# A change to a kernel

A Trainium2 kernel in Tile. Each change is traced through the code before it is run; then its result is given, and at the end why.

## The inputs

From the reference program:

~~~python
D_MODEL = 2048
BATCH = 1
SEQ = 256
DEPTH = 1
D_MIX = D_MODEL
D_LRU = D_MIX // 2
D_RET = D_MIX - D_LRU
LRU_BLOCKS = 8
LRU_BLOCK_W = D_LRU // LRU_BLOCKS
CONV_W = 4
LRU_C = 8.0
RET_HEADS = 8
RET_HD = D_RET // RET_HEADS
CHUNK = 128
ROPE_BASE = 10000.0
D_FF = ((8 * D_MODEL + 3 * 256 - 1) // (3 * 256)) * 256
EPS = 1e-6
SPLITS = (D_LRU, 2 * D_LRU, 2 * D_LRU + D_RET, 2 * D_LRU + 2 * D_RET, 2 * D_LRU + 3 * D_RET)
D_IN = 2 * D_LRU + 4 * D_RET
kernel_name = "hymba_rglru_retention_hybrid"
_drawn_inputs = setup_inputs
def setup_inputs(seed: int = 0) -> dict:
    key = jax.random.key(seed)
    ks = jax.random.split(key, 20)
    f32 = jnp.float32
    def nrm(k, shape, scale):
        return jax.random.normal(k, shape, f32) * scale
    u = jax.random.uniform(ks[8], (DEPTH, D_LRU), f32, 0.9, 0.999)
    s = u ** (1.0 / LRU_C)
    lru_lambda = jnp.log(s) - jnp.log1p(-s)
    return {
        "x": nrm(ks[0], (BATCH, SEQ, D_MODEL), 1.0),
        "ln1_w": 1.0 + nrm(ks[1], (DEPTH, D_MODEL), 0.02),
        "w_in": nrm(ks[2], (DEPTH, D_MODEL, D_IN), D_MODEL ** -0.5),
        "conv_w": nrm(ks[3], (DEPTH, CONV_W, D_LRU), CONV_W ** -0.5),
        "conv_b": nrm(ks[4], (DEPTH, D_LRU), 0.01),
        "gate_a_w": nrm(ks[5], (DEPTH, LRU_BLOCKS, LRU_BLOCK_W, LRU_BLOCK_W), LRU_BLOCK_W ** -0.5),
        "gate_a_b": nrm(ks[6], (DEPTH, D_LRU), 0.01),
        "gate_x_w": nrm(ks[7], (DEPTH, LRU_BLOCKS, LRU_BLOCK_W, LRU_BLOCK_W), LRU_BLOCK_W ** -0.5),
        "gate_x_b": nrm(ks[9], (DEPTH, D_LRU), 0.01),
        "lru_lambda": lru_lambda,
        "ret_gn_w": 1.0 + nrm(ks[10], (DEPTH, D_RET), 0.02),
        "w_out": nrm(ks[11], (DEPTH, D_MIX, D_MODEL), D_MIX ** -0.5),
        "ln2_w": 1.0 + nrm(ks[12], (DEPTH, D_MODEL), 0.02),
        "w_ffn_gate": nrm(ks[13], (DEPTH, D_MODEL, D_FF), D_MODEL ** -0.5),
        "w_ffn_up": nrm(ks[14], (DEPTH, D_MODEL, D_FF), D_MODEL ** -0.5),
        "w_ffn_down": nrm(ks[15], (DEPTH, D_FF, D_MODEL), D_FF ** -0.5),
        "final_norm_w": 1.0 + nrm(ks[16], (D_MODEL,), 0.02),
    }
def setup_inputs(seed=0):
    import zlib
    import numpy as np
    out = dict(_drawn_inputs(seed))
    spreads = {}
    factors = {'ln1_w': 2.929,
     'conv_b': 9.048,
     'gate_a_b': 64.0,
     'gate_x_b': 64.0,
     'ret_gn_w': 6.952,
     'ln2_w': 4.275,
     'final_norm_w': 8.456}
    for name, (base, spread) in spreads.items():
        noise = np.random.default_rng([zlib.crc32(name.encode()), seed]).standard_normal(out[name].shape)
        drawn = base * np.exp(spread * noise) if base else spread * noise
        out[name] = __import__('jax').numpy.asarray(drawn.astype(out[name].dtype))
    for name, factor in factors.items():
        out[name] = (out[name] * factor).astype(out[name].dtype)
    return out
~~~

## The kernel

This version passes the check below. Parts that the changes do not touch are left out, as marked.

~~~python
import math
from contextlib import ExitStack
import concourse.bass as bass
import concourse.tile as tile
from concourse import mybir
from concourse._compat import with_exitstack
F32 = mybir.dt.float32
F32R = mybir.dt.float32r
AF = mybir.ActivationFunctionType
ALU = mybir.AluOpType
PSUM = bass.MemoryType.PSUM
P = 128
D = 2048
S = 256
KT = D // P
DFF = 5632
FT = DFF // P
NLRU = 8
NH = 8
EPS = 1e-6
TINY = 1e-30
C_LN1, C_LN2, C_CW, C_CB, C_BA, C_BX, C_LAM, C_GN = 0, 16, 32, 64, 72, 80, 88, 96
N_SMALL = 104
SUMMED = 2
@with_exitstack
def tile_hymba_layer(ctx: ExitStack, tc: tile.TileContext, A: dict, out: bass.AP):
    nc = tc.nc
    v, act, pool, pe = nc.vector, nc.scalar, nc.gpsimd, nc.tensor
    cpool = ctx.enter_context(tc.tile_pool(name="consts", bufs=1))
    apool = ctx.enter_context(tc.tile_pool(name="acts", bufs=54))
    xpool = ctx.enter_context(tc.tile_pool(name="resid", bufs=10))
    rpool = ctx.enter_context(tc.tile_pool(name="raw", bufs=7))
    wpool = ctx.enter_context(tc.tile_pool(name="split", bufs=4))
    tpool = ctx.enter_context(tc.tile_pool(name="tmp", bufs=8))
    epool = ctx.enter_context(tc.tile_pool(name="conv", bufs=2))
    pmm = ctx.enter_context(tc.tile_pool(name="pmm", bufs=4, space=PSUM))
    paux = ctx.enter_context(tc.tile_pool(name="paux", bufs=4, space=PSUM))
    counter = [0]
    def nm(s):
        counter[0] += 1
        return f"{s}_{counter[0]}"
    def act_tile(name, dt=F32):
        return apool.tile([P, 512], dt, tag="act", name=nm(name))
    def tmp(name):
        return tpool.tile([P, S], F32, tag="tmp", name=nm(name))
    def bank(name):
        return pmm.tile([P, 512], F32, tag="mm", name=nm(name))
    def aux(name):
        return paux.tile([P, 512], F32, tag="aux", name=nm(name))
    xt = []
    for i in range(KT // 2):
        xt.append(xpool.tile([P, 512], F32, tag="xh", name=f"x_{i}"))
    small = cpool.tile([P, N_SMALL], F32, name="small")
    def xs(k):
        return xt[k // 2][:, (k % 2) * S : (k % 2) * S + S]
    ident = cpool.tile([P, P], F32, name="ident")
    ones = cpool.tile([P, P], F32, name="ones")
    eps_t = cpool.tile([P, 1], F32, name="eps_t")
    v.memset(ones, 1.0)
    v.memset(eps_t, EPS)
    warm = cpool.tile([P, 1], F32, name="warm")
    act.activation(out=warm, in_=eps_t, func=AF.Tanh)
    ps_warm = aux("warm")
    for _ in range(9):
        pe.matmul(ps_warm[:, :P], ones, ones, start=True, stop=True)
    def col(c):
        return small[:, c : c + 1]
    def split(dst_h, dst_l, src):
        act.copy(out=dst_h, in_=src)
        v.tensor_tensor(out=dst_l, in0=src, in1=dst_h.bitcast(F32), op=ALU.subtract)
    class Unit:
        def __init__(self, src, pieces=1, before=None, after=None):
            self.src, self.pieces, self.before, self.after = src, pieces, before, after
            self.h, self.l = [], []
        def load(self, j):
            raw = rpool.tile([P, 1024], F32, tag="raw", name=nm("raw"))
            h = wpool.tile([P, 1024], F32R, tag="wh", name=nm("wh"))
            l = wpool.tile([P, 1024], F32R, tag="wl", name=nm("wl"))
            n = 1024 // self.pieces
            for p in range(self.pieces):
                o = p * n
                nc.sync.dma_start(out=raw[:, o : o + n], in_=self.src[:, j * 1024 + o : j * 1024 + o + n])
                if self.before:
                    self.before(j * self.pieces + p)
            for p in range(self.pieces):
                o = p * n
                split(h[:, o : o + n], l[:, o : o + n], raw[:, o : o + n])
                if self.after:
                    self.after(j * self.pieces + p)
            self.h.append(h)
            self.l.append(l)
        def part(self, k, w, c0, cw):
            o = k * w + c0
            j, o = o // 1024, o % 1024
            return self.h[j][:, o : o + cw], self.l[j][:, o : o + cw]
    halfway = []
    program = []
    def mm_fm(ps, wh, wl, hl, first, last):
        pe.matmul(ps, wh, hl, start=first, stop=False)
        pe.matmul(ps[:, :S], wl, hl[:, :S], start=False, stop=last)
    def mm_fm1(ps, wh, wl, hl, first, last):
        pe.matmul(ps, wh, hl[:, :S], start=first, stop=False)
        pe.matmul(ps, wh, hl[:, S:], start=False, stop=False)
        pe.matmul(ps, wl, hl[:, :S], start=False, stop=last)
    def mm_tm(ps, hl, t, wh, wl, first, last):
        if isinstance(hl, tuple):
            h, l, o = hl
            ah, al = h[:, o + t * P : o + t * P + P], l[:, o + t * P : o + t * P + P]
        else:
            ah, al = hl[:, t * P : t * P + P], hl[:, S + t * P : S + t * P + P]
        pe.matmul(ps, ah, wh, start=first, stop=False)
        pe.matmul(ps, ah, wl, start=False, stop=False)
        pe.matmul(ps, al, wh, start=False, stop=last)
    def halves(ps, dst):
        act.copy(out=dst, in_=ps[:, S : 2 * S])
        v.tensor_tensor(out=dst, in0=ps[:, :S], in1=dst, op=ALU.add)
    def fm_tile(unit, acts, order, post, one=False, room=bank):
        def run():
            ps = room("fm")
            for n, k in enumerate(order):
                if n == 8 and halfway:
                    halfway.pop()()
                wh, wl = unit.part(k, P, 0, P)
                if one:
                    mm_fm1(ps[:, :S], wh, wl, acts[k], n == 0, n == len(order) - 1)
                else:
                    mm_fm(ps, wh, wl, acts[k], n == 0, n == len(order) - 1)
            post(ps)
        program.append(([unit], run))
    def tm_block(units, acts, post, together=1, split=()):
        pieces = [(0, 0, 512)] + [(1, c0, cw) for c0, cw in split or [(0, 512)]]
        ps = {}
        def mm(unit, i, k, piece):
            t, c0, cw = piece
            wh, wl = unit.part(k, 512, c0, cw)
            first, last = i == 0 and k == 0, i == len(units) - 1 and k == 3
            mm_tm(ps[piece][:, c0 : c0 + cw], acts(4 * i + k), t, wh, wl, first, last)
        def chunk(first, group):
            def run():
                if first == 0:
                    for piece in pieces:
                        ps[piece] = bank("tm")
                its = [(unit, first + n, k) for n, unit in enumerate(group) for k in range(4)]
                if first + len(group) < len(units):
                    for it in its:
                        for piece in pieces:
                            mm(*it, piece)
                    return
                for piece in pieces:
                    for it in its:
                        mm(*it, piece)
                    t, c0, cw = piece
                    post(t, ps[piece], c0, cw)
            return run
        n = len(units) - together
        for i in range(n):
            program.append(([units[i]], chunk(i, [units[i]])))
        program.append((units[n:], chunk(n, units[n:])))
    later = []
    def defer(steps, f):
        later.append([steps, f])
    def tick():
        due = []
        for e in later:
            e[0] -= 1
        due = [e for e in later if e[0] <= 0]
        for e in due:
            later.remove(e)
        for e in due:
            e[1]()
    def rsqrt_small(dst, var, scale, n):
        t0 = cpool.tile([P, n], F32, name=nm("rs0"))
        t1 = cpool.tile([P, n], F32, name=nm("rs1"))
        act.activation(out=t1, in_=var, func=AF.Sqrt, scale=scale, bias=eps_t)
        v.tensor_scalar(out=t0, in0=var, scalar1=scale, scalar2=EPS, op0=ALU.mult, op1=ALU.add)
        v.reciprocal(out=t1, in_=t1)
        v.tensor_tensor(out=t0, in0=t0, in1=t1, op=ALU.mult)
        v.tensor_tensor(out=t0, in0=t0, in1=t1, op=ALU.mult)
        v.tensor_scalar(out=t0, in0=t0, scalar1=-0.5, scalar2=1.5, op0=ALU.mult, op1=ALU.add)
        v.tensor_tensor(out=dst, in0=t0, in1=t1, op=ALU.mult)
    def rms_scale(sumsq, r_tok, r_bc, then=None):
        ps = aux("rms")
# ... lines 183 to 190 left out
        def spread():
            ps2 = aux("rmsb")
            pe.matmul(ps2[:, :S], ones, dg, start=True, stop=True)
            act.copy(out=r_bc, in_=ps2[:, :S])
            if then:
                then()
        halfway.append(spread)
    r1_tok = cpool.tile([P, 2], F32, name="r1_tok")
    r1 = cpool.tile([P, S], F32, name="r1")
    r2_tok = cpool.tile([P, 2], F32, name="r2_tok")
    sumsq = cpool.tile([P, 512], F32, name="sumsq")
# ... lines 202 to 219 left out
    c2 = cpool.tile([P, NLRU], F32, name="c2")
# ... lines 221 to 225 left out
    def pair(lst, n, name):
        if lst[n // 2] is None:
            lst[n // 2] = act_tile(name)
        return lst[n // 2][:, (n % 2) * S : (n % 2) * S + S]
    def load_gates():
        for i in range(4):
            raw = act_tile("gw")
            nc.sync.dma_start(out=raw, in_=A["gates"][i])
            gw[i] = (act_tile("gh", F32R), act_tile("gl", F32R))
            split(gw[i][0], gw[i][1], raw)
    def lru_decay():
        lam = small[:, C_LAM : C_LAM + NLRU]
        n8 = [P, NLRU]
        al, e, q, s, p = (cpool.tile(n8, F32, name=nm("lam")) for _ in range(5))
# ... lines 240 to 244 left out
        for _ in range(3):
# ... lines 246 to 257 left out
    def lru_in(n, ps):
        xe = epool.tile([P, 260], F32, tag="xe", name=nm("xe"))
        pool.memset(xe[:, 0:3], 0.0)
        v.tensor_tensor(out=xe[:, 3 : 3 + S], in0=ps[:, :S], in1=r1, op=ALU.mult)
        c = pair(xc, n, "xc")
        act.activation(out=c, in_=xe[:, 0:S], func=AF.Identity, scale=col(C_CW + n), bias=col(C_CB + n))
        for tap in range(1, 4):
            v.scalar_tensor_tensor(
                out=c, in0=xe[:, tap : tap + S], scalar=col(C_CW + 8 * tap + n), in1=c, op0=ALU.mult, op1=ALU.add
            )
        xcs[n] = act_tile("xcs", F32R)
        split(xcs[n][:, :S], xcs[n][:, S:], c)
    def lru_gate(n):
        c = pair(xc, n, "xc")
        ps = aux("gate")
# ... lines 273 to 283 left out
    def lru_roots():
        for i in range(4):
            root[i] = act_tile("root")
            act.activation(out=root[i], in_=tt[i], func=AF.Sqrt)
    def lru_scan(n):
        t, s = pair(tt, n, "tt"), pair(root, n, "root")
        p, a, b = tmp("p"), tmp("a"), tmp("b")
        v.scalar_tensor_tensor(out=p, in0=t, scalar=1.0, in1=s, op0=ALU.add, op1=ALU.mult)
        v.reciprocal(out=p, in_=p)
        v.scalar_tensor_tensor(out=a, in0=t, scalar=1.0, in1=s, op0=ALU.subtract, op1=ALU.mult)
        v.scalar_tensor_tensor(out=a, in0=a, scalar=-1.0, in1=p, op0=ALU.mult, op1=ALU.mult)
        act.activation(out=b, in_=s, func=AF.Square)
        v.tensor_tensor(out=b, in0=b, in1=t, op=ALU.add)
        v.tensor_tensor(out=b, in0=b, in1=p, op=ALU.mult)
        v.tensor_tensor(out=b, in0=b, in1=pair(iu, n, "iu"), op=ALU.mult)
        v.tensor_tensor_scan(out=pair(hs, n, "hs"), data0=a, data1=b, initial=0.0, op0=ALU.mult, op1=ALU.add)
    y = [None] * KT
    def lru_out(n, ps):
        g, q = tmp("g"), tmp("q")
        v.tensor_tensor(out=g, in0=ps[:, :S], in1=r1, op=ALU.mult)
        act.activation(out=q, in_=g, func=AF.Square, scale=math.sqrt(0.044715))
        v.scalar_tensor_tensor(out=q, in0=q, scalar=1.0, in1=g, op0=ALU.add, op1=ALU.mult)
        act.activation(out=q, in_=q, func=AF.Tanh, scale=math.sqrt(2.0 / math.pi))
        v.scalar_tensor_tensor(out=g, in0=q, scalar=1.0, in1=g, op0=ALU.add, op1=ALU.mult)
        v.scalar_tensor_tensor(out=g, in0=g, scalar=0.5, in1=pair(hs, n, "hs"), op0=ALU.mult, op1=ALU.mult)
        hl = act_tile("y", F32R)
        split(hl[:, :S], hl[:, S:], g)
        y[n] = hl
    trig = [None]
    cr = cpool.tile([P, S], F32, name="cr")
    sr = cpool.tile([P, S], F32, name="sr")
# ... lines 315 to 319 left out
    def load_ret():
        for h in range(NH):
            decay[h] = act_tile("decay")
            pool.dma_start(out=decay[h][:, :384], in_=A["decay"][h])
    def rope_tables():
        pool.tensor_tensor(out=cr, in0=trig[0][:, :S], in1=r1, op=ALU.mult)
        pool.tensor_tensor(out=sr, in0=trig[0][:, S:], in1=r1, op=ALU.mult)
    half = {}
# ... lines 328 to 330 left out
        half[(which, j, e)] = t
# ... lines 332 to 344 left out
    def v_out(c, t, ps):
        vv[2 * t + c] = act_tile("v")
        act.activation(out=vv[2 * t + c], in_=ps, func=AF.Copy, scale=r1_tok[:, t : t + 1])
    def rg_out(c, t, ps):
        g, s = act_tile("rg"), act_tile("sg")
        act.activation(out=g, in_=ps, func=AF.Copy, scale=r1_tok[:, t : t + 1])
        act.activation(out=s, in_=g, func=AF.Tanh, scale=0.5)
        v.scalar_tensor_tensor(out=s, in0=s, scalar=1.0, in1=g, op0=ALU.add, op1=ALU.mult)
        sg[2 * t + c] = s
    def head(h):
        cs = slice(S * (h % 2), S * (h % 2) + S)
        q, k = qk[("q", h // 2)][:, cs], qk[("k", h // 2)][:, cs]
        ps = aux("sc")
        pe.matmul(ps[:, 0:S], k[:, 0:P], q, start=True, stop=True)
        pe.matmul(ps[:, S : S + P], k[:, P:S], q[:, P:S], start=True, stop=True)
        sc = act_tile("sc")
        v.tensor_tensor(out=sc[:, :384], in0=ps[:, :384], in1=decay[h][:, :384], op=ALU.mult)
        def pv():
            c, o = h // 4, (h % 4) * P
            po = aux("pv")
            v0, v1 = vv[c][:, o : o + P], vv[2 + c][:, o : o + P]
            pe.matmul(po[:, 0:P], sc[:, 0:P], v0, start=True, stop=True)
            pe.matmul(po[:, P : 2 * P], sc[:, P : 2 * P], v0, start=True, stop=False)
            pe.matmul(po[:, P : 2 * P], sc[:, 2 * P : 3 * P], v1, start=False, stop=True)
            for t in range(2):
                if oo[2 * t + c] is None:
                    oo[2 * t + c] = act_tile("o")
                act.copy(out=oo[2 * t + c][:, o : o + P], in_=po[:, t * P : t * P + P])
        defer(1, pv)
    mv = cpool.tile([P, 16, 2], F32, name="mv")
    gr = cpool.tile([P, 16], F32, name="gr")
    gnh = cpool.tile([P, NH], F32, name="gnh")
    def group_norm():
        for t in range(2):
            for h in range(NH):
                o = oo[2 * t + h // 4][:, (h % 4) * P : (h % 4) * P + P]
                st = epool.tile([P, 6], F32, tag="st", name=nm("st"))
                v.bn_stats(out=st, in_=o)
                v.bn_aggr(out=mv[:, 8 * t + h, :], in_=st)
        rsqrt_small(gr, mv[:, :, 1], 1.0, 16)
        v.tensor_scalar(out=gnh, in0=small[:, C_GN : C_GN + NH], scalar1=0.5, scalar2=None, op0=ALU.mult)
    def group_norm_apply(i):
        t, c = i % 2, i // 2
        for h in range(4 * c, 4 * c + 4):
            o = oo[2 * t + c][:, (h % 4) * P : (h % 4) * P + P]
            n = 8 * t + h
            pool.tensor_scalar(
                out=o, in0=o, scalar1=mv[:, n, 0:1], scalar2=gr[:, n : n + 1], op0=ALU.subtract, op1=ALU.mult
            )
        o = oo[2 * t + c]
        pool.tensor_tensor(out=o, in0=o, in1=sg[2 * t + c], op=ALU.mult)
    def ret_y(h):
        ps = aux("yt")
        for t in range(2):
            o = oo[2 * t + h // 4][:, (h % 4) * P : (h % 4) * P + P]
            pe.transpose(ps[:, t * P : t * P + P], o, ident)
        hl = act_tile("y", F32R)
        g = gnh[:, h : h + 1]
        act.activation(out=hl[:, :S], in_=ps[:, :S], func=AF.Copy, scale=g)
        v.scalar_tensor_tensor(
            out=hl[:, S:], in0=ps[:, :S], scalar=g, in1=hl[:, :S].bitcast(F32), op0=ALU.mult, op1=ALU.subtract
        )
        y[NLRU + h] = hl
    hh = [None] * (KT // 2)
    hf = [None]
    class Left:
        names = ("a11", "a21", "a12", "a22", "s1", "s2", "s3", "s4")
        def __init__(self, f, sums):
            self.h, self.l = [act_tile("ah", F32R)], [act_tile("al", F32R)]
            split(self.h[0], self.l[0], f)
            if sums:
                a11, a21, a12, a22 = (f[:, n * P : n * P + P] for n in range(4))
                g = act_tile("s")
                s1, s2, s3, s4 = (g[:, n * P : n * P + P] for n in range(4))
                v.tensor_tensor(out=s1, in0=a22, in1=a21, op=ALU.subtract)
                v.tensor_tensor(out=s2, in0=a11, in1=s1, op=ALU.add)
                v.tensor_tensor(out=s3, in0=a11, in1=a21, op=ALU.subtract)
                v.tensor_tensor(out=s4, in0=a12, in1=s2, op=ALU.subtract)
                self.h.append(act_tile("sh", F32R))
                self.l.append(act_tile("sl", F32R))
                split(self.h[1], self.l[1], g)
        def __getitem__(self, which):
            n = self.names.index(which)
            o = n % 4 * P
            return self.h[n // 4][:, o : o + P], self.l[n // 4][:, o : o + P]
    def out_post(f, ps):
        x = xs(f)
        if f < KT - 2:
            t = act_tile("op")[:, :S]
            halves(ps, t)
            v.tensor_tensor(out=x, in0=x, in1=t, op=ALU.add)
        else:
            v.tensor_tensor(out=x, in0=ps[:, :S], in1=x, op=ALU.add)
        if f % 2 == 0:
            hf[0] = act_tile("hf")
        act.activation(out=hf[0][:, (f % 2) * S : (f % 2) * S + S], in_=x, func=AF.Copy, scale=col(C_LN2 + f))
        if f % 2:
            hh[f // 2] = Left(hf[0], f // 2 < SUMMED)
        sq = sumsq[:, :S] if f == 0 else act_tile("sq")[:, :S]
        act.activation(out=sq, in_=x, func=AF.Square)
        if f:
            v.tensor_tensor(out=sumsq[:, :S], in0=sumsq[:, :S], in1=sq, op=ALU.add)
    r2_half = cpool.tile([P, 2], F32, name="r2_half")
    r2_sq = cpool.tile([P, 2], F32, name="r2_sq")
    def norm2():
        ps = bank("rms")
        for t in range(2):
            pe.matmul(ps[:, 2 * t : 2 * t + 2], sumsq[:, t * P : t * P + P], ones[:, 0:2], start=True, stop=True)
        rsqrt_small(r2_tok, ps[:, 0:4:2], 1.0 / D, 2)
        v.tensor_scalar(out=r2_half, in0=r2_tok, scalar1=0.5, scalar2=None, op0=ALU.mult)
        v.tensor_tensor(out=r2_sq, in0=r2_half, in1=r2_tok, op=ALU.mult)
    htok = {}
    def resid_tok(cb):
        for t in range(2):
            ps = bank("ht")
            for i in range(4):
                pe.transpose(ps[:, i * P : i * P + P], xs(4 * cb + i)[:, t * P : t * P + P], ident)
            htok[(cb, t)] = xpool.tile([P, 512], F32, tag="xh", name=nm("htok"))
            act.copy(out=htok[(cb, t)], in_=ps)
    NB = DFF // 512
    ff = [None] * (FT // 2)
    ffh = [None] * (FT // 2)
    ffl = [None] * (FT // 2)
    class Quad:
        def __init__(self, j, i):
            self.src, self.sums = A["w_gu"][j * (KT // 2) + i], i < SUMMED
            self.parts = {}
        def cut(self, names, raw):
            h, l = (wpool.tile([P, 1024], F32R, tag=g, name=nm(g)) for g in ("wh", "wl"))
            split(h, l, raw)
            for n, name in enumerate(names):
                self.parts[name] = h[:, n * 512 : n * 512 + 512], l[:, n * 512 : n * 512 + 512]
        def load(self, half):
            r = rpool.tile([P, 1024], F32, tag="raw", name=nm("raw"))
            nc.sync.dma_start(out=r, in_=self.src[:, half * 1024 : half * 1024 + 1024])
            if not self.sums:
                self.cut(("b22", "b21") if half else ("b11", "b12"), r)
                return
            if half == 0:
                self.ra = r
                self.parts["b11"] = act_tile("bh", F32R), act_tile("bl", F32R)
                split(*self.parts["b11"], r[:, :512])
                return
            b11, b12, b22, b21 = self.ra[:, :512], self.ra[:, 512:], r[:, :512], r[:, 512:]
            ta, tb = (rpool.tile([P, 1024], F32, tag="raw", name=nm("sum")) for _ in range(2))
            t1, t2, t3, t4 = ta[:, :512], ta[:, 512:], tb[:, :512], tb[:, 512:]
            v.tensor_tensor(out=t1, in0=b11, in1=b12, op=ALU.add)
            v.tensor_tensor(out=t2, in0=t1, in1=b22, op=ALU.add)
            self.cut(("t1", "t2"), ta)
            v.tensor_tensor(out=t3, in0=b12, in1=b22, op=ALU.add)
            v.tensor_tensor(out=t4, in0=t2, in1=b21, op=ALU.add)
            self.cut(("t3", "t4"), tb)
            self.cut(("b22", "b21"), r)
    EIGHT = (
        ("c11", "a11", "b11"), ("c11", "a12", "b21"), ("c21", "a21", "b11"), ("c21", "a22", "b21"),
        ("c12", "a11", "b12"), ("c12", "a12", "b22"), ("c22", "a21", "b12"), ("c22", "a22", "b22"),
    )
    SEVEN = (
        ("p1", "a11", "b11"), ("p5", "s1", "t1"), ("p6", "s2", "t2"), ("p7", "s3", "t3"),
        ("c11", "a12", "b21"), ("c21", "a22", "t4"), ("c12", "s4", "b22"),
    )
    def ffn_block(j):
        quads = [Quad(j, i) for i in range(KT // 2)]
        todo = [(i, p) for i, q in enumerate(quads) for p in (SEVEN if q.sums else EIGHT)]
        firsts, lasts = {}, {}
        for n, (i, (c, _, _)) in enumerate(todo):
            firsts.setdefault(c, n)
            lasts[c] = n
        ps, at = {}, [0]
        post = ffn_post(j, ps)
        def step(i):
            def run():
                while at[0] < len(todo) and todo[at[0]][0] == i:
                    n, (c, a, b) = at[0], todo[at[0]][1]
                    if firsts[c] == n:
                        ps[c] = (bank if c[0] == "p" else aux)(c)
                    (ah, al), (bh, bl) = hh[i][a], quads[i].parts[b]
                    pe.matmul(ps[c], ah, bh, start=firsts[c] == n, stop=False)
                    pe.matmul(ps[c], ah, bl, start=False, stop=False)
                    pe.matmul(ps[c], al, bh, start=False, stop=lasts[c] == n)
                    if lasts[c] == n:
                        post(c)
                    at[0] += 1
                if j == 0 and i == SUMMED:
                    norm2()
                if j == 0 and i > 3:
                    resid_tok(i - 4)
            return run
        for i, q in enumerate(quads):
            program.append(([q], step(i)))
    def ffn_post(j, ps):
        part = {}
        def other(c, name, a, b, op=ALU.subtract):
            part[c] = act_tile(name)
            v.tensor_tensor(out=part[c], in0=a, in1=b, op=op)
        def gated(t):
            g, u, th = part["c21" if t else "c11"], part["c22" if t else "c12"], act_tile("th")
            act.activation(out=th, in_=g, func=AF.Tanh, scale=r2_half[:, t : t + 1])
            v.scalar_tensor_tensor(out=g, in0=th, scalar=1.0, in1=g, op0=ALU.add, op1=ALU.mult)
            v.scalar_tensor_tensor(out=g, in0=u, scalar=r2_sq[:, t : t + 1], in1=g, op0=ALU.mult, op1=ALU.mult)
        def turn(b):
            pt = bank("ft")
            for c in range(2):
                for t, g in enumerate((part["c11"], part["c21"])):
                    o = c * S + t * P
                    pe.transpose(pt[:, o : o + P], g[:, (2 * b + c) * P : (2 * b + c) * P + P], ident)
            ff[2 * j + b] = act_tile("ff")
            act.copy(out=ff[2 * j + b], in_=pt)
        def post(c):
            if c == "p1":
                part["c11"] = act_tile("c11")
                act.copy(out=part["c11"], in_=ps[c])
            elif c == "p7":
                n = act_tile("n")
                v.tensor_tensor(out=n, in0=ps["p6"], in1=part["c11"], op=ALU.subtract)
                other("c12", "c12", n, ps["p5"])
                other("c21", "c21", n, ps["p7"])
                other("c22", "c22", part["c21"], ps["p5"])
            elif c in ("c11", "c12", "c22"):
                v.tensor_tensor(out=part[c], in0=ps[c], in1=part[c], op=ALU.add)
            elif c == "c21":
                v.tensor_tensor(out=part[c], in0=ps[c], in1=part[c], op=ALU.subtract)
            if c == "c12":
                gated(0)
            if c == "c22":
                gated(1)
                defer(3, lambda: turn(0))
                defer(4, lambda: turn(1))
        return post
    def ff_split(p):
        ffh[p], ffl[p] = act_tile("ffh", F32R), act_tile("ffl", F32R)
        split(ffh[p], ffl[p], ff[p])
    fw = [None] * 4
    def load_fw():
        for c in range(4):
            fw[c] = act_tile("fw")
            nc.sync.dma_start(out=fw[c], in_=A["final_norm_w"][c * 512 : c * 512 + 512].partition_broadcast(P))
    ssq = cpool.tile([P, 2, 5], F32, name="ssq")
    pre = cpool.tile([P, 2], F32, name="pre")
    m3 = cpool.tile([P, 2], F32, name="m3")
    r3 = cpool.tile([P, 2], F32, name="r3")
    def down_post(cb, t, ps, c0, cw):
        h = htok[(cb, t)][:, c0 : c0 + cw]
        n = cb + (c0 > 0)
        v.tensor_tensor(out=h, in0=ps[:, c0 : c0 + cw], in1=h, op=ALU.add)
        j = act_tile("junk")
        act.activation(out=j[:, :cw], in_=h, func=AF.Square, accum_out=ssq[:, t, n : n + 1])
        if c0 + cw < 512 or cb < 3:
            pool.tensor_tensor(out=h, in0=h, in1=fw[cb][:, c0 : c0 + cw], op=ALU.mult)
            if (cb, t) == (2, 0):
                act.activation(out=warm, in_=ssq[:, t, n : n + 1], func=AF.Sqrt)
            if n == 2 + t:
                p = pre[:, t : t + 1]
                v.tensor_reduce(out=p, in_=ssq[:, t, : n + 1], axis=mybir.AxisListType.X, op=ALU.add)
                v.tensor_scalar(out=p, in0=p, scalar1=1.0 / D, scalar2=EPS, op0=ALU.mult, op1=ALU.add)
            return
        q, r, w = ssq[:, t, n : n + 1], r3[:, t : t + 1], m3[:, t : t + 1]
        act.activation(out=r, in_=q, func=AF.Sqrt, scale=1.0 / D, bias=pre[:, t : t + 1])
        v.tensor_scalar(out=w, in0=q, scalar1=1.0 / D, scalar2=pre[:, t : t + 1], op0=ALU.mult, op1=ALU.add)
        v.reciprocal(out=r, in_=r)
        v.tensor_scalar(out=w, in0=w, scalar1=-0.5, scalar2=r, op0=ALU.mult, op1=ALU.mult)
        v.tensor_scalar(out=w, in0=w, scalar1=r, scalar2=1.5, op0=ALU.mult, op1=ALU.add)
        v.tensor_scalar(out=r, in0=w, scalar1=r, scalar2=None, op0=ALU.mult)
        rows = out[t * P : t * P + P, :]
        for c in (0, 1, 3, 2):
            z = htok[(c, t)]
            if c == 3:
                v.scalar_tensor_tensor(
                    out=h, in0=h, scalar=r, in1=fw[cb][:, c0 : c0 + cw], op0=ALU.mult, op1=ALU.mult
                )
                if c0:
                    v.tensor_scalar(out=z[:, :c0], in0=z[:, :c0], scalar1=r, scalar2=None, op0=ALU.mult)
            elif c == 2 and t == 0:
                pool.tensor_scalar(out=z, in0=z, scalar1=r, scalar2=None, op0=ALU.mult)
            elif c == 1:
                act.activation(out=z, in_=z, func=AF.Copy, scale=r)
            else:
                v.tensor_scalar(out=z, in0=z, scalar1=r, scalar2=None, op0=ALU.mult)
            (act if c % 2 and t else nc.sync).dma_start(out=rows[:, c * 512 : c * 512 + 512], in_=z)
    def load_x(k):
        if k == 0:
            nc.sync.dma_start(out=small, in_=A["small"])
        if k < 2:
            nc.sync.dma_start(out=xt[0][:, k * S : k * S + S], in_=A["x"][0][:, k * S : k * S + S])
        elif k % 2 == 0:
            nc.sync.dma_start(out=xt[k // 2], in_=A["x"][k // 2])
    g0 = [
        Unit(A["w_lx0"][i], 2, lambda k, i=i: load_x(4 * i + k), lambda k, i=i: make_u(4 * i + k)) for i in range(4)
    ]
    g0_ps = []
    def group0(i):
        def run():
            if i == 0:
                for _ in range(4):
                    g0_ps.append(bank("g0"))
            for k in range(4):
                a = u[4 * i + k]
                for p in range(3):
                    for f in range(4):
                        wh, wl = g0[i].part(k, 512, f * P, P)
                        pe.matmul(
                            g0_ps[f][:, :S], (wh, wh, wl)[p], a[:, S:] if p == 1 else a[:, :S],
                            start=i == 0 and k == 0 and p == 0, stop=i == 3 and k == 3 and p == 2,
                        )
                if i == 3 and k == 2:
                    rms_scale(sumsq[:, :S], r1_tok, r1, then)
            if i == 1:
                nc.sync.dma_start(out=ident, in_=A["ident"])
            if i == 3:
                load_gates()
                trig[0] = act_tile("trig")
                nc.sync.dma_start(out=trig[0], in_=A["trig"])
        def then():
            for n in range(4):
                lru_in(n, g0_ps[n])
                defer(5 + n, lambda n=n: lru_gate(n))
            lru_decay()
        return run
    for i in range(4):
        program.append(([g0[i]], group0(i)))
    for n in range(4, NLRU):
        def post(ps, n=n):
            defer(1, lambda: lru_in(n, ps))
            defer(9, lambda: lru_gate(n))
            if n == NLRU - 1:
                defer(10, lru_roots)
                for m in range(NLRU):
                    defer((12, 15, 18, 20, 22, 24, 26, 28)[m], lambda m=m: lru_scan(m))
        fm_tile(Unit(A["w_lx1"][n - 4]), u, range(KT), post, one=True, room=aux if n < 6 else bank)
    first = [True]
    for which in ("k", "q"):
        for j in range(4):
            for e in range(2):
                def post(ps, which=which, j=j, e=e):
                    if first[0]:
                        rope_tables()
                        first[0] = False
                    if (which, j, e) == ("q", 1, 0):
                        load_ret()
                    qk_half(which, j, e, ps)
                fm_tile(Unit(A["w_" + which][2 * j + e]), u, range(KT), post)
    for c in range(2):
        tm_block([Unit(A["w_v"][4 * c + i]) for i in range(4)], lambda k: u[k], lambda t, ps, c0, cw, c=c: v_out(c, t, ps))
    for c in range(2):
        def post(t, ps, c0, cw, c=c):
            rg_out(c, t, ps)
            if t == 1 and c == 1:
                defer(2, group_norm)
                for i in range(4):
                    defer(2, lambda i=i: group_norm_apply(i))
                for h in range(NH):
                    defer(7 + h // 4, lambda h=h: ret_y(h))
        tm_block([Unit(A["w_rg"][4 * c + i]) for i in range(4)], lambda k: u[k], post)
    head_at = len(program) - 8
    for n in range(NLRU):
        fm_tile(Unit(A["w_lg"][n]), u, range(KT), lambda ps, n=n: lru_out(n, ps), one=True)
    order = list(range(6)) + list(range(NLRU, KT)) + [6, 7]
    for f in range(KT):
        fm_tile(Unit(A["w_out"][f]), y, order, lambda ps, f=f: out_post(f, ps), one=f >= KT - 2)
    for j in range(NB):
        ffn_block(j)
    for cb in range(4):
        if cb == 0:
            program.append(([], load_fw))
        units = [
            Unit(A["w_down"][11 * cb + i], 1, (lambda k, i=i: ff_split(2 * i + k)) if cb == 0 else None)
            for i in range(11)
        ]
        tm_block(
            units, lambda k: (ffh[k // 2], ffl[k // 2], (k % 2) * S),
            lambda t, ps, c0, cw, cb=cb: down_post(cb, t, ps, c0, cw),
            together=2 if cb == 3 else 1, split=[(0, 256), (256, 256)] if cb == 3 else (),
        )
    AHEAD = 3
    loads = [(un, j) for units, _ in program for un in units for j in range(2)]
    done, need = 0, 0
    for step, (units, run) in enumerate(program):
        need += 2 * len(units)
        while done < min(len(loads), need + AHEAD):
            un, j = loads[done]
            un.load(j)
            done += 1
        if head_at <= step < head_at + NH:
            head(step - head_at)
        run()
        tick()
    while later:
        tick()
def _fm(w, np):
    k, n = w.shape
    return w.reshape(k // P, P, n // P, P).transpose(2, 1, 0, 3).reshape(n // P, P, k)
def _tm(w, np):
    k, n = w.shape
    a = w.reshape(k // 512, 4, P, n // 512, 512).transpose(3, 0, 2, 1, 4)
    return a.reshape(n // 512 * (k // 512), P, 2048)
def _quads(left, right, np):
    k, n = left.shape
    a, b = (w.reshape(k // 256, 2, P, n // 512, 512).transpose(3, 0, 1, 2, 4) for w in (left, right))
    q = np.stack([a[:, :, 0], b[:, :, 0], b[:, :, 1], a[:, :, 1]], axis=3)
    return q.reshape(n // 512 * (k // 256), P, 2048)
def _rope_order(np):
    idx = []
    for j in range(NH // 2):
        for e in range(2):
            for h in (2 * j, 2 * j + 1):
                idx.extend(range(h * P + 64 * e, h * P + 64 * e + 64))
    return np.array(idx)
def kernel(**inputs):
    import numpy as np
    import concourse.bacc as bacc
    from concourse.bass_utils import run_bass_kernel_spmd
# ... lines 756 to 760 left out
    def cols(a):
        return a.reshape(-1, P).T
    arrays = {
        "x": g["x"][0].T.reshape(KT // 2, 2, P, S).transpose(0, 2, 1, 3).reshape(KT // 2, P, 512),
        "small": np.concatenate(
            [
                cols(g["ln1_w"][0]), cols(g["ln2_w"][0]), cols(g["conv_w"][0].reshape(-1)), cols(g["conv_b"][0]),
                cols(g["gate_a_b"][0]), cols(g["gate_x_b"][0]), cols(g["lru_lambda"][0]), cols(g["ret_gn_w"][0]),
            ],
            axis=1,
        ),
        "gates": np.stack([g["gate_a_w"][0], g["gate_x_w"][0]], axis=1)
        .reshape(4, 2, 2, P, P).transpose(0, 3, 1, 2, 4).reshape(4, P, 512),
        "w_lx0": _tm(seg[0][:, :512], np),
        "w_lx1": _fm(seg[0][:, 512:], np),
        "w_lg": _fm(seg[1], np),
        "w_q": _fm(seg[2][:, rope], np),
        "w_k": _fm(seg[3][:, rope], np),
        "w_v": _tm(seg[4], np),
        "w_rg": _tm(seg[5], np),
        "w_out": _fm(g["w_out"][0], np),
        "w_gu": _quads(g["w_ffn_gate"][0], g["w_ffn_up"][0], np),
        "w_down": _tm(g["w_ffn_down"][0], np),
        "final_norm_w": g["final_norm_w"],
    }
    pos = np.arange(S, dtype=f32)
    inv = (f32(10000.0) ** (-np.arange(0, P, 2, dtype=f32) / f32(P))).astype(f32)
    ang = (pos[:, None] * inv[None, :]).astype(f32)
    trig = np.concatenate([np.cos(ang).T, np.sin(ang).T], axis=1).astype(f32)
    arrays["trig"] = np.concatenate([trig, trig], axis=0)
    lg = np.log1p(-np.exp2(-5.0 - np.arange(NH, dtype=np.float64)))
    i, j = np.arange(S)[None, :], np.arange(P)[:, None]
    dec = np.where(i >= j, np.exp(lg[:, None, None] * np.maximum(i - j, 0)), 0.0) * P**-0.5
    arrays["decay"] = np.concatenate([dec, dec[:, :, :P]], axis=2).astype(f32)
    arrays["ident"] = np.eye(P, dtype=f32)
    nc = bacc.Bacc("TRN2", target_bir_lowering=False, num_devices=1)
    feed, aps = {}, {}
    for name, a in arrays.items():
        a = np.ascontiguousarray(a)
        feed[f"in_{name}"] = a
        aps[name] = nc.dram_tensor(f"in_{name}", a.shape, mybir.dt.from_np(a.dtype), kind="ExternalInput").ap()
    out = nc.dram_tensor("out", (S, D), F32, kind="ExternalOutput").ap()
    with tile.TileContext(nc, schedule_with_timeline_sim=True) as tc:
        tile_hymba_layer(tc, aps, out)
    r = run_bass_kernel_spmd(nc, [feed], core_ids=[0])
    return r.results[0]["out"].reshape(1, S, D)
~~~

## The check

Each version is built for the chip and then run in the instruction-level simulator with its race detector on. The run must end, and the outputs must be finite and agree with the reference within bounds. A version can fail by a data race, a semaphore race, a deadlock, NaN or inf, wrong values, a read of memory that it has not written, or a refusal by the build. The simulator fills memory that was never written with NaN and refuses most reads of bytes that still belong to an earlier tile. Tile gives a tile its slot at its first write; tiles of one tag take their slots in the order in which the code first writes them, while other ready work may be reordered; a deadlock over slots is found when the kernel is built.

## Change 1, to the kernel above

~~~diff
--- before.py
+++ after.py
@@ -22,17 +22,20 @@
 C_LN1, C_LN2, C_CW, C_CB, C_BA, C_BX, C_LAM, C_GN = 0, 16, 32, 64, 72, 80, 88, 96
 N_SMALL = 104
 SUMMED = 2
+SUMMED_DOWN = 5
 @with_exitstack
 def tile_hymba_layer(ctx: ExitStack, tc: tile.TileContext, A: dict, out: bass.AP):
     nc = tc.nc
     v, act, pool, pe = nc.vector, nc.scalar, nc.gpsimd, nc.tensor
     cpool = ctx.enter_context(tc.tile_pool(name="consts", bufs=1))
-    apool = ctx.enter_context(tc.tile_pool(name="acts", bufs=54))
+    apool = ctx.enter_context(tc.tile_pool(name="acts", bufs=58))
     xpool = ctx.enter_context(tc.tile_pool(name="resid", bufs=10))
-    rpool = ctx.enter_context(tc.tile_pool(name="raw", bufs=7))
+    rpool = ctx.enter_context(tc.tile_pool(name="raw", bufs=5))
     wpool = ctx.enter_context(tc.tile_pool(name="split", bufs=4))
-    tpool = ctx.enter_context(tc.tile_pool(name="tmp", bufs=8))
-    epool = ctx.enter_context(tc.tile_pool(name="conv", bufs=2))
+    early = ctx.enter_context(ExitStack())
+    epool = early.enter_context(tc.tile_pool(name="conv", bufs=2))
+    tpool = early.enter_context(tc.tile_pool(name="tmp", bufs=8))
+    late = []
     pmm = ctx.enter_context(tc.tile_pool(name="pmm", bufs=4, space=PSUM))
     paux = ctx.enter_context(tc.tile_pool(name="paux", bufs=4, space=PSUM))
     counter = [0]
@@ -41,6 +44,8 @@
         return f"{s}_{counter[0]}"
     def act_tile(name, dt=F32):
         return apool.tile([P, 512], dt, tag="act", name=nm(name))
+    def late_tile(name, dt=F32):
+        return late[0].tile([P, 512], dt, tag="late", name=nm(name))
     def tmp(name):
         return tpool.tile([P, S], F32, tag="tmp", name=nm(name))
     def bank(name):
@@ -463,11 +468,9 @@
             act.copy(out=htok[(cb, t)], in_=ps)
     NB = DFF // 512
     ff = [None] * (FT // 2)
-    ffh = [None] * (FT // 2)
-    ffl = [None] * (FT // 2)
     class Quad:
-        def __init__(self, j, i):
-            self.src, self.sums = A["w_gu"][j * (KT // 2) + i], i < SUMMED
+        def __init__(self, src, sums, before=None):
+            self.src, self.sums, self.before = src, sums, before
             self.parts = {}
         def cut(self, names, raw):
             h, l = (wpool.tile([P, 1024], F32R, tag=g, name=nm(g)) for g in ("wh", "wl"))
@@ -477,6 +480,8 @@
         def load(self, half):
             r = rpool.tile([P, 1024], F32, tag="raw", name=nm("raw"))
             nc.sync.dma_start(out=r, in_=self.src[:, half * 1024 : half * 1024 + 1024])
+            if half == 0 and self.before:
+                self.before()
             if not self.sums:
                 self.cut(("b22", "b21") if half else ("b11", "b12"), r)
                 return
@@ -503,35 +508,49 @@
         ("p1", "a11", "b11"), ("p5", "s1", "t1"), ("p6", "s2", "t2"), ("p7", "s3", "t3"),
         ("c11", "a12", "b21"), ("c21", "a22", "t4"), ("c12", "s4", "b22"),
     )
-    def ffn_block(j):
-        quads = [Quad(j, i) for i in range(KT // 2)]
-        todo = [(i, p) for i, q in enumerate(quads) for p in (SEVEN if q.sums else EIGHT)]
+    def block(quads, lefts, post, ps, tail=(), after=None):
+        n = len(quads) - (2 if tail else 0)
+        todo = [(i, c, a, b, 0, 512) for i, q in enumerate(quads[:n]) for c, a, b in (SEVEN if q.sums else EIGHT)]
+        for c, c0, cw in tail:
+            todo += [(n, c, a, b, c0, cw, i) for i in range(n, len(quads)) for o, a, b in EIGHT if o == c[:3]]
         firsts, lasts = {}, {}
-        for n, (i, (c, _, _)) in enumerate(todo):
-            firsts.setdefault(c, n)
-            lasts[c] = n
-        ps, at = {}, [0]
-        post = ffn_post(j, ps)
+        for m, (_, c, *_) in enumerate(todo):
+            firsts.setdefault(c, m)
+            lasts[c] = m
+        at = [0]
         def step(i):
             def run():
                 while at[0] < len(todo) and todo[at[0]][0] == i:
-                    n, (c, a, b) = at[0], todo[at[0]][1]
-                    if firsts[c] == n:
-                        ps[c] = (bank if c[0] == "p" else aux)(c)
-                    (ah, al), (bh, bl) = hh[i][a], quads[i].parts[b]
-                    pe.matmul(ps[c], ah, bh, start=firsts[c] == n, stop=False)
-                    pe.matmul(ps[c], ah, bl, start=False, stop=False)
-                    pe.matmul(ps[c], al, bh, start=False, stop=lasts[c] == n)
-                    if lasts[c] == n:
+                    m, (_, c, a, b, c0, cw, *q) = at[0], todo[at[0]]
+                    if firsts[c] == m:
+                        ps[c] = (aux if c in ("c11", "c12", "c21", "c22") else bank)(c)
+                    q = q[0] if q else i
+                    (ah, al), (bh, bl) = lefts[q][a], (t[:, c0 : c0 + cw] for t in quads[q].parts[b])
+                    p, last = ps[c][:, c0 : c0 + cw], lasts[c] == m
+                    pe.matmul(p, ah, bh, start=firsts[c] == m, stop=False)
+                    pe.matmul(p, ah, bl, start=False, stop=False)
+                    pe.matmul(p, al, bh, start=False, stop=last)
+                    if last:
                         post(c)
                     at[0] += 1
-                if j == 0 and i == SUMMED:
-                    norm2()
-                if j == 0 and i > 3:
-                    resid_tok(i - 4)
+                if after:
+                    after(i)
             return run
-        for i, q in enumerate(quads):
-            program.append(([q], step(i)))
+        for i in range(n):
+            program.append(([quads[i]], step(i)))
+        if tail:
+            program.append((quads[n:], step(n)))
+    def ffn_block(j):
+        def after(i):
+            if j == 0 and i == SUMMED:
+                norm2()
+            if j == 0 and i > 3:
+                resid_tok(i - 4)
+            if j == NB - 1 and i == 0:
+                load_fw()
+        ps = {}
+        quads = [Quad(A["w_gu"][j * (KT // 2) + i], i < SUMMED) for i in range(KT // 2)]
+        block(quads, hh, ffn_post(j, ps), ps, after=after)
     def ffn_post(j, ps):
         part = {}
         def other(c, name, a, b, op=ALU.subtract):
@@ -568,25 +587,70 @@
                 gated(0)
             if c == "c22":
                 gated(1)
-                defer(3, lambda: turn(0))
-                defer(4, lambda: turn(1))
+                wait = SUMMED_DOWN if j == NB - 1 else SUMMED
+                defer(wait + 1, lambda: turn(0))
+                defer(wait + 2, lambda: turn(1))
         return post
-    def ff_split(p):
-        ffh[p], ffl[p] = act_tile("ffh", F32R), act_tile("ffl", F32R)
-        split(ffh[p], ffl[p], ff[p])
     fw = [None] * 4
     def load_fw():
         for c in range(4):
-            fw[c] = act_tile("fw")
+            fw[c] = late_tile("fw")
             nc.sync.dma_start(out=fw[c], in_=A["final_norm_w"][c * 512 : c * 512 + 512].partition_broadcast(P))
     ssq = cpool.tile([P, 2, 5], F32, name="ssq")
     pre = cpool.tile([P, 2], F32, name="pre")
     m3 = cpool.tile([P, 2], F32, name="m3")
     r3 = cpool.tile([P, 2], F32, name="r3")
-    def down_post(cb, t, ps, c0, cw):
+    dl = [None] * (FT // 2)
+    def down_block(d):
+        ps = {}
+        def make(p):
+            dl[p] = Left(ff[p], p < SUMMED_DOWN)
+        def tile_of(c):
+            return 2 * d + int(c[2]) - 1, int(c[1]) - 1
+        def into(c, a, b=None, op=ALU.add):
+            h = htok[tile_of(c)]
+            t = a
+            if b is not None:
+                t = act_tile("part")
+                v.tensor_tensor(out=t, in0=a, in1=b, op=ALU.subtract)
+            v.tensor_tensor(out=h, in0=h, in1=t, op=op)
+            return t
+        def post(c):
+            if c == "p1":
+                ps["a1"] = act_tile("part")
+                act.copy(out=ps["a1"], in_=ps[c])
+                into("c11", ps["a1"])
+            elif c == "p7":
+                n = act_tile("n")
+                v.tensor_tensor(out=n, in0=ps["p6"], in1=ps["a1"], op=ALU.subtract)
+                into("c12", n, ps["p5"])
+                m = into("c21", n, ps["p7"], ALU.subtract)
+                into("c22", m, ps["p5"])
+            elif c[0] == "c":
+                cb, t = tile_of(c)
+                if d and c == "c22":
+                    h = htok[cb, t]
+                    v.tensor_tensor(out=h[:, :S], in0=ps[c][:, :S], in1=h[:, :S], op=ALU.add)
+                    down_post(cb, t, 0, S)
+                    v.tensor_tensor(out=h[:, S:], in0=ps[c][:, S:], in1=h[:, S:], op=ALU.add)
+                elif c == "c22b":
+                    h = htok[cb, t][:, S:]
+                    v.tensor_tensor(out=h, in0=ps[c][:, S:], in1=h, op=ALU.add)
+                    down_post(cb, t, S, S)
+                else:
+                    h = htok[cb, t]
+                    v.tensor_tensor(out=h, in0=ps[c], in1=h, op=ALU.add)
+                    down_post(cb, t, 0, 512)
+        n = FT // 2
+        quads = [
+            Quad(A["w_down"][d * n + i], i < SUMMED_DOWN, (lambda i=i: make(i)) if d == 0 else None) for i in range(n)
+        ]
+        tail = [("c11", 0, 512), ("c12", 0, 512), ("c21", 0, 512)]
+        tail += [("c22", 0, S), ("c22b", S, S)] if d else [("c22", 0, 512)]
+        block(quads, dl, post, ps, tail)
+    def down_post(cb, t, c0, cw):
         h = htok[(cb, t)][:, c0 : c0 + cw]
         n = cb + (c0 > 0)
-        v.tensor_tensor(out=h, in0=ps[:, c0 : c0 + cw], in1=h, op=ALU.add)
         j = act_tile("junk")
         act.activation(out=j[:, :cw], in_=h, func=AF.Square, accum_out=ssq[:, t, n : n + 1])
         if c0 + cw < 512 or cb < 3:
@@ -701,20 +765,14 @@
     order = list(range(6)) + list(range(NLRU, KT)) + [6, 7]
     for f in range(KT):
         fm_tile(Unit(A["w_out"][f]), y, order, lambda ps, f=f: out_post(f, ps), one=f >= KT - 2)
+    def swap():
+        early.close()
+        late.append(ctx.enter_context(tc.tile_pool(name="late", bufs=5)))
+    program.append(([], swap))
     for j in range(NB):
         ffn_block(j)
-    for cb in range(4):
-        if cb == 0:
-            program.append(([], load_fw))
-        units = [
-            Unit(A["w_down"][11 * cb + i], 1, (lambda k, i=i: ff_split(2 * i + k)) if cb == 0 else None)
-            for i in range(11)
-        ]
-        tm_block(
-            units, lambda k: (ffh[k // 2], ffl[k // 2], (k % 2) * S),
-            lambda t, ps, c0, cw, cb=cb: down_post(cb, t, ps, c0, cw),
-            together=2 if cb == 3 else 1, split=[(0, 256), (256, 256)] if cb == 3 else (),
-        )
+    for d in range(2):
+        down_block(d)
     AHEAD = 3
     loads = [(un, j) for units, _ in program for un in units for j in range(2)]
     done, need = 0, 0
@@ -737,6 +795,10 @@
     k, n = w.shape
     a = w.reshape(k // 512, 4, P, n // 512, 512).transpose(3, 0, 2, 1, 4)
     return a.reshape(n // 512 * (k // 512), P, 2048)
+def _sides(w):
+    k, n = w.shape
+    a = w.reshape(k, n // 1024, 2, 512)
+    return (a[:, :, e].reshape(k, n // 2) for e in range(2))
 def _quads(left, right, np):
     k, n = left.shape
     a, b = (w.reshape(k // 256, 2, P, n // 512, 512).transpose(3, 0, 1, 2, 4) for w in (left, right))
@@ -780,7 +842,7 @@
         "w_rg": _tm(seg[5], np),
         "w_out": _fm(g["w_out"][0], np),
         "w_gu": _quads(g["w_ffn_gate"][0], g["w_ffn_up"][0], np),
-        "w_down": _tm(g["w_ffn_down"][0], np),
+        "w_down": _quads(*_sides(g["w_ffn_down"][0]), np),
         "final_norm_w": g["final_norm_w"],
     }
     pos = np.arange(S, dtype=f32)
~~~

### Trace

**1. Hunks in order.**
- `SUMMED_DOWN = 5`; `apool` 54→58, `rpool` 7→5; `epool` and `tpool` move onto `early`.
- `late_tile`, tag `late`.
- `ffh`/`ffl` removed; `Quad` takes `src`, `sums`, `before`.
- `Quad.load` calls `before()` at half 0.
- `ffn_block` becomes `block` with a tail; `load_fw` moves to `j == NB - 1, i == 0`.
- The turns of block 10 are deferred 6 and 7 steps; `fw` goes to `late`.
- `down_block`: `dl[p] = Left(...)`, `into`, PSUM tags `mm` and `aux`; `down_post` loses its add.
- `swap` closes `early` and opens `late` (5 bufs); two down blocks.
- `_sides`; `w_down` goes through `_quads`.

**2. SBUF space per partition.** An act slot is 2 KiB, a raw slot 4 KiB. Acts grow by 8 KiB and raw shrinks by 8 KiB. `early` holds tmp 8×1024 = 8192, xe 2×1040 = 2080 and st 2×24, so 10320 bytes before padding. `late` needs 5×2048 = 10240. If `late` reuses the freed range, the total does not grow. No SBUF pool opens between `early` and `swap`; only the PSUM pools `pmm` and `paux` do. Whether closing out of order across memory spaces is allowed, the Trainium skill does not say, so this stays a risk of refusal.

**3. Are tmp or conv tiles used after `swap`?** The printed users are `lru_in`, `lru_scan`, `lru_out` and `group_norm`. Their deferrals (at most 28 steps, from the eighth step group) expire during the k, q, v and rg steps, long before the `w_out` tiles end. `lru_gate`, `make_u`, `qk_half` and `rms_scale` are partly left out. `load_fw` runs in block 10, after `late.append`.

**4. Layout.** `_sides` of (5632, 2048) gives left = column blocks 0 and 2, right = 1 and 3, each 1024 wide. `_quads` yields 2×22 entries, index `d*22 + i`. `tile_of`: c11→(2d,0), c12→(2d+1,0), c21→(2d,1), c22 and c22b→(2d+1,1). `turn` writes `o = c * S + t * P`, so `ff` holds k0t0, k0t1, k1t0, k1t1, which is a11, a21, a12, a22 as `Left` reads them. The layouts agree.

**5. Algebra.** In `ffn_post`, n = p6 − p1, part c12 = n − p5, part c21 = n − p7, part c22 = part c21 − p5, and c21 = ps − part. In `down_block`, h11 gets p1, h12 gets n − p5, h21 loses m = n − p7, h22 gets m − p5, and each then adds `ps[c]`. The signs match term for term. Each vector op has at most one PSUM input: `n` and `m` are SBUF.

**6. PSUM groups.** For a down block n = 20. In quad 0, p1, p5, p6, p7 take four `mm` banks and c11, c21, c12 take `aux`. c22 starts at quad 5 in the fourth `aux` bank. For d = 1 the tail adds c22 on columns 0:256 with `start=False`, continuing its sum. c22b opens its own `mm` bank with start at its first entry, columns 256:512. The post of c22 adds both halves, and c22b adds the tail's share of the upper half. No second start lands in an open bank.

**7. `mm` slots against the turns.** Block 10's c22 posts in its step 7, and that step's `tick` already counts one. Defer 6 fires after down step 4 (ticks: step 7, 0, 1, 2, 3, 4), defer 7 after step 5. p7's last entry is in quad 4, and its post frees all four banks. `pt` therefore finds a slot. `ff[20]` is read by `make(20)`, loaded around step 18, after the turn.

Block 9's turns fire in block 10's steps 1 and 2, as before. `make(0)` runs during block 10's step 6, with `ff[0]` long written.

**8. Statistics.** Order of posts: d = 0 gives (0,0), (1,0), (0,1), (1,1). d = 1 gives (2,0) with `pre` over ssq[0,:3], then (3,0) final, reading htok (0..2,0), all weighted. Then come (2,1), (3,1) low half with n = 3 and `pre` over ssq[1,:4], and c22b with n = 4, final. Every `ssq` column is written before it is read.

**9. Act slots.** Can 58 slots hold the down operands? `dl` lives through both blocks: 5×4 + 17×2 = 54 tiles. While d = 0 runs, each `ff[p]` turns into 2 or 4 tiles and then dies.
- End of d = 0: 54 plus `junk`, 55.
- d = 1, summed quads: `Quad.load` takes `bh`, `bl` per quad. With `AHEAD = 3`, step i has loaded 2(i+1)+3 halves, so quads i, i+1 and half 0 of i+2 are written ahead of step i's matmuls in code order. That is 6 tiles.
- The tail step of d = 0 has need = 44 and loads up to 47: quad 0 both halves and quad 1 half 0 of d = 1, before the tail's matmuls.

At that point all 54 `dl` tiles are written, `make(21)` included, and none dies before d = 1's steps. Quad 0 adds `bh`, `bl` (56) and quad 1 adds two more (58). These four are freed only by d = 1's p1 matmuls in steps 0 and 1.

**10. The tail of d = 0.** `post("c11")` calls `down_post`, which runs `j = act_tile("junk")` and writes it on ScalarE. It needs slot 59. Which live tile could be released?
- `dl[*]` is read in d = 1, last for quad 0 in its step 0.
- `bh`/`bl` of quad 0 is read by d = 1's p1 products.

The p1 products need only an `mm` bank, and those are free, so ready work could be moved ahead. If the scheduler issues those three matmuls early, two slots come free and `junk` proceeds. The order of first writes in tag `act` is kept, since `bh`/`bl` were written earlier. The `wh`/`wl` tags have 4 slots each, taken in order: quad 20 (2), quad 21 (2), then quad 0's three cuts, which wait for tail matmuls. The tail matmuls need only their open `aux` banks and no act tile. Quad 1's `bh` follows in `act` order only. No cycle forms.

**11. d = 1, steps 0 to 4.** Step 0 loads quad 2's `bh`/`bl`, needing two slots, which p1 of quad 0 frees. Step 0's c11, c21, c12 need `aux` banks, freed by the d = 0 adds that precede each `down_post`; those adds need no act tile. `dl[0]` then frees 4 slots, and each later step frees more. At step 4, `a1`, `n` and three `part` tiles fit in the 16 or more freed.

**12. Raw slots, 5.** A summed quad holds `ra`, `r`, `ta`, `tb`: 4. The next `raw` takes the fifth. `ta` frees after its cut and `t4`, `ra` after `t3`. The cuts wait on `wh` slots held by the previous quad (3 of 4), whose matmuls need no later raw tile. The chain always advances.

**13. Mid d = 0.** At step 4 about 7 `dl` (5×4 + 2×2 = 24), 13 `ff`, 2 parts of block 10 and 5 post tiles are live, near 46. At step 0, block 10's 16 `hh` plus 4 sum tiles are already released. During block 10's last step the count is 20 `hh`, 20 `ff`, about 5 parts, and 2 quads of `dl` and `bh` (12, less 2 `ff`), near 55 plus one `g`. Early `hh` tiles have died by then, which leaves room.

**14. Weighing.** Layout, algebra, PSUM groups and statistics close. The riskiest access is the `junk` write in the tail of d = 0, with all 58 act slots taken. It is closed by `pe.matmul(p, al, bh, ...)` and its two neighbours for d = 1's p1, which are ready and release `bh`/`bl`, provided ready work is reordered. A slot deadlock ranks first among possible faults, and a refusal over the pool swap second. Neither is certain, so the forecast is a pass.

Verdict before the run: it passes the check (chance of passing: 60 in 100).

### Result

The version passed the check.

## Why change 1 passed

A near version deadlocked:

~~~text
DeadlockException: Deadlock detected!
Tile ft_909_4823 (needed by I-4824, InstMatmult from kernel.py::567) is waiting for a slot of tag 'mm' of pool 'pmm' (bufs=4); all of that tag's slots are held by p1_902_4795, p5_903_4799, p6_904_4803, p7_905_4807.
Tile c11_985_5165 (needed by I-5166, InstMatmult from kernel.py::530) is waiting for a slot of tag 'aux' of pool 'paux' (bufs=4); all of that tag's slots are held by c11_906_4811, c12_908_4819, c21_907_4815, c22_930_4910.
Tile wh_974_5135 (needed by I-5137, InstTensorCopy from kernel.py::74) is waiting for a slot of tag 'wh' of pool 'split' (bufs=4); all of that tag's slots are held by wh_958_5067, wh_960_5073, wh_962_5077, wh_972_5129.
[cut]
~~~

From that version to this one:

~~~diff
--- before.py
+++ after.py
@@ -23,5 +23,5 @@
 N_SMALL = 104
 SUMMED = 2
-SUMMED_DOWN = 2
+SUMMED_DOWN = 5
 @with_exitstack
 def tile_hymba_layer(ctx: ExitStack, tc: tile.TileContext, A: dict, out: bass.AP):
@@ -547,4 +547,6 @@
             if j == 0 and i > 3:
                 resid_tok(i - 4)
+            if j == NB - 1 and i == 0:
+                load_fw()
         ps = {}
         quads = [Quad(A["w_gu"][j * (KT // 2) + i], i < SUMMED) for i in range(KT // 2)]
@@ -770,6 +772,4 @@
     for j in range(NB):
         ffn_block(j)
-        if j == 0:
-            program.append(([], load_fw))
     for d in range(2):
         down_block(d)
~~~

The delicate place is when `turn` takes `pt = bank("ft")`. All four `mm` slots hold p1, p5, p6, p7 until the last summed quad posts. `defer(wait + 1, ...)` counts program steps, one `tick()` each. With `wait = SUMMED` = 2 the three ticks are step 7, step 0 and step 1, so `ft` comes just after p7's post.

The near version had `program.append(([], load_fw))` after block 0, an extra step and so an extra tick. Block 0's first turn then fired after step 0 of block 1 (ticks: step 7, the `load_fw` step, step 0). The message fits: `ft_909` follows `p1_902` to `c12_908` with no name between, and those four p tiles hold `mm`.

Reordering cannot rescue it, by the check's rule that tiles of one tag are first written in code order. `ff` (tag `act`) waits on `ft`. The `act` tiles that drain the p banks are written after `ff`, so the banks never free. The `aux` and `wh` waits follow from that.

This version calls `load_fw()` inside `after(i)`, which adds no tick. The other differing line, `SUMMED_DOWN`, does not bear on this fault: it reaches only the down blocks and block 10's `wait`, which grows with it. In the original kernel the extra step preceded a `tm_block` holding two banks, so `ft` found room. Tile found the deadlock while building, so no program resulted.

On a chip. No chip run of this version is shown, and a pass in the simulator leaves that open.

The trace in hindsight. Step 7 decided it: it counted ticks against p7's post for block 10 (6 ticks, firing after down step 4) and block 9. It did not remark that `load_fw()` inside `after` adds no tick, and step 14 ranked the `junk` write as riskiest instead of the turn's timing.

Step 3 is false in "expire during the k, q, v and rg steps": `defer(2, group_norm)` is set in the last rg step and fires in the first `w_lg` step, still before `swap`. Step 7 is inexact in saying that p7's post frees all four banks: p1's bank is freed by the copy in p1's own post, and p7's post frees the other three.

Step 3 left `lru_gate`, `make_u`, `qk_half` and `rms_scale` unseen; steps 2 and 10 rested on guesses about the builder. The result settles both: the pool swap builds, and 58 act slots give no deadlock.

To carry over. Where deferred work is timed by counting program steps, recount the ticks whenever a step is added or moved, even one with no matmuls, and check that the deferred PSUM tile finds a free slot of its tag or is requested only after the tiles holding its tag's slots can be drained.
